# Softmax score banks, probability turns and PE order in the attention head-pair loop

A Trainium2 kernel in Tile, reviewed for correctness before it was run.

## The reference

~~~python
import jax, jax.numpy as jnp
from jax import lax
import numpy as np
D_MODEL = 1024
BATCH = 1
SEQ = 256
DEPTH = 4
GRID_W = 64
CTX_LEN = 256
N_MIXERS = 3
D_FF = 4 * D_MODEL
EPS = 1e-6
GLA_HEADS = 4
GLA_KEY_DIM = D_MODEL // 2
GLA_VAL_DIM = D_MODEL
GLA_DK = GLA_KEY_DIM // GLA_HEADS
GLA_DV = GLA_VAL_DIM // GLA_HEADS
GLA_RANK = 16
GLA_TAU = 16.0
GLA_CHUNK = 64
CONV_WIDTH = 31
CONV_PAD = CONV_WIDTH // 2
ATTN_HEAD_DIM = 64
ATTN_Q_HEADS = D_MODEL // ATTN_HEAD_DIM
ATTN_KV_HEADS = 4
ATTN_GROUP = ATTN_Q_HEADS // ATTN_KV_HEADS
ATTN_Q_DIM = ATTN_Q_HEADS * ATTN_HEAD_DIM
ATTN_KV_DIM = ATTN_KV_HEADS * ATTN_HEAD_DIM
ATTN_BLOCK = 128
ATTN_SCALE = ATTN_HEAD_DIM ** -0.5
ROPE_THETA = 10000.0
N_GLA = (DEPTH + 2) // 3
N_CONV = (DEPTH + 1) // 3
N_ATTN = DEPTH // 3
kernel_name = "hybrid_gla_conformer_gqa_dit_trunk"
def rms_norm(x, g):
    xf = x.astype(jnp.float32)
    y = xf * lax.rsqrt(jnp.mean(xf * xf, axis=-1, keepdims=True) + EPS)
    return (y * g.astype(jnp.float32)).astype(x.dtype)
def layer_norm(x, g, b):
    xf = x.astype(jnp.float32)
    mu = jnp.mean(xf, axis=-1, keepdims=True)
    xc = xf - mu
    y = xc * lax.rsqrt(jnp.mean(xc * xc, axis=-1, keepdims=True) + EPS)
    return (y * g.astype(jnp.float32) + b.astype(jnp.float32)).astype(x.dtype)
def split_heads(t, n):
    B, L, _ = t.shape
    return t.reshape(B, L, n, -1).transpose(0, 2, 1, 3)
def axial_rope_tables(row_idx, col_idx):
    n = ATTN_HEAD_DIM // 4
    inv = ROPE_THETA ** (-jnp.arange(n, dtype=jnp.float32) / n)
    ang = jnp.concatenate([row_idx.astype(jnp.float32)[:, None] * inv,
                           col_idx.astype(jnp.float32)[:, None] * inv], axis=-1)
    return jnp.cos(ang), jnp.sin(ang)
def apply_rope(x, cos, sin):
    half = x.shape[-1] // 2
    cos = cos.astype(x.dtype)
    sin = sin.astype(x.dtype)
    x1, x2 = x[..., :half], x[..., half:]
    return jnp.concatenate([x1 * cos - x2 * sin, x2 * cos + x1 * sin], axis=-1)
def gla_chunk_scan(q, k, v, logg, s0):
    B, H, L, _ = q.shape
    n = L // GLA_CHUNK
    def to_chunks(a):
        return jnp.moveaxis(a.reshape(B, H, n, GLA_CHUNK, a.shape[-1]), 2, 0)
    mask = jnp.tril(jnp.ones((GLA_CHUNK, GLA_CHUNK), dtype=bool))
    def step(s, inp):
        qc, kc, vc, gc = inp
        b = jnp.cumsum(gc, axis=-2)
        b_last = b[..., -1:, :]
        qb = qc * jnp.exp(b)
        kb = kc * jnp.exp(-b)
        a = jnp.where(mask, jnp.einsum('bhid,bhjd->bhij', qb, kb), 0.0)
        o = jnp.einsum('bhid,bhde->bhie', qb, s) + jnp.einsum('bhij,bhje->bhie', a, vc)
        kd = kc * jnp.exp(b_last - b)
        s_new = jnp.exp(b_last[..., 0, :])[..., None] * s + jnp.einsum('bhjd,bhje->bhde', kd, vc)
        return s_new, o
    s_fin, o = lax.scan(step, s0, (to_chunks(q), to_chunks(k), to_chunks(v), to_chunks(logg)))
    o = jnp.moveaxis(o, 0, 2).reshape(B, H, L, v.shape[-1])
    return o, s_fin
def gla_mixer(h_ctx, h_lat, w_in, w_g1, w_g2, b_g, g_head, w_out, need_ctx):
    f32 = jnp.float32
    def project(h):
        z = h @ w_in
        q, k, v, r = jnp.split(z, [GLA_KEY_DIM, 2 * GLA_KEY_DIM, 2 * GLA_KEY_DIM + GLA_VAL_DIM], axis=-1)
        q = split_heads(q, GLA_HEADS).astype(f32) * (GLA_DK ** -0.5)
        k = split_heads(k, GLA_HEADS).astype(f32)
        v = split_heads(v, GLA_HEADS).astype(f32)
        gates = []
        for d in range(2):
            zg = (h @ w_g1[d]) @ w_g2[d] + b_g[d]
            gates.append(split_heads(jax.nn.log_sigmoid(zg.astype(f32)) / GLA_TAU, GLA_HEADS))
        return q, k, v, r, gates[0], gates[1]
    qc, kc, vc, rc, gcf, gcb = project(h_ctx)
    ql, kl, vl, rl, glf, glb = project(h_lat)
    def flip(a):
        return jnp.flip(a, axis=2)
    B = h_lat.shape[0]
    s0 = jnp.zeros((B, GLA_HEADS, GLA_DK, GLA_DV), f32)
    oc_f, s_f = gla_chunk_scan(qc, kc, vc, gcf, s0)
    oc_b, s_b = gla_chunk_scan(flip(qc), flip(kc), flip(vc), flip(gcb), s0)
    ol_f, _ = gla_chunk_scan(ql, kl, vl, glf, s_f)
    ol_b, _ = gla_chunk_scan(flip(ql), flip(kl), flip(vl), flip(glb), s_b)
    def finish(o, r, dtype):
        o = rms_norm(o, g_head)
        o = o.transpose(0, 2, 1, 3).reshape(o.shape[0], o.shape[2], GLA_VAL_DIM).astype(dtype)
        return (o * jax.nn.silu(r)) @ w_out
    y_lat = finish(ol_f + flip(ol_b), rl, h_lat.dtype)
    y_ctx = finish(oc_f + flip(oc_b), rc, h_ctx.dtype) if need_ctx else None
    return y_ctx, y_lat
def conformer_conv(h, w_pw1, b_pw1, w_dw, b_dw, ln_g, ln_b, w_pw2, b_pw2):
    z = h @ w_pw1 + b_pw1
    a, gt = jnp.split(z, 2, axis=-1)
    u = a * jax.nn.sigmoid(gt)
    u = lax.conv_general_dilated(u, w_dw[:, None, :], window_strides=(1,),
                                 padding=[(CONV_PAD, CONV_PAD)],
                                 dimension_numbers=('NWC', 'WIO', 'NWC'),
                                 feature_group_count=D_MODEL) + b_dw
    u = jax.nn.silu(layer_norm(u, ln_g, ln_b))
    return u @ w_pw2 + b_pw2
def sdpa(q, k, v):
    s = jnp.einsum('bkgqd,bksd->bkgqs', q, k).astype(jnp.float32) * ATTN_SCALE
    p = jax.nn.softmax(s, axis=-1).astype(v.dtype)
    return jnp.einsum('bkgqs,bksd->bkgqd', p, v)
def gqa_mixer(h_ctx, h_lat, w_qkv, g_q, g_k, w_out, cos, sin, need_ctx):
    def project(h, rope):
        B, L, _ = h.shape
        z = h @ w_qkv
        q, k, v = jnp.split(z, [ATTN_Q_DIM, ATTN_Q_DIM + ATTN_KV_DIM], axis=-1)
        q = rms_norm(q.reshape(B, L, ATTN_KV_HEADS, ATTN_GROUP, ATTN_HEAD_DIM), g_q).transpose(0, 2, 3, 1, 4)
        k = rms_norm(k.reshape(B, L, ATTN_KV_HEADS, ATTN_HEAD_DIM), g_k).transpose(0, 2, 1, 3)
        v = v.reshape(B, L, ATTN_KV_HEADS, ATTN_HEAD_DIM).transpose(0, 2, 1, 3)
        if rope:
            q = apply_rope(q, cos, sin)
            k = apply_rope(k, cos, sin)
        return q, k, v
    def merge(o):
        B, _, _, L, _ = o.shape
        return o.transpose(0, 3, 1, 2, 4).reshape(B, L, ATTN_Q_DIM) @ w_out
    qc, kc, vc = project(h_ctx, False)
    ql, kl, vl = project(h_lat, True)
    y_ctx = merge(sdpa(qc, kc, vc)) if need_ctx else None
    k_all = jnp.concatenate([kc, kl], axis=2)
    v_all = jnp.concatenate([vc, vl], axis=2)
    B, KV, G, L, hd = ql.shape
    nb = L // ATTN_BLOCK
    qb = jnp.moveaxis(ql.reshape(B, KV, G, nb, ATTN_BLOCK, hd), 3, 0)
    ob = lax.map(lambda qq: sdpa(qq, k_all, v_all), qb)
    ol = jnp.moveaxis(ob, 0, 3).reshape(B, KV, G, L, hd)
    return y_ctx, merge(ol)
def sq_relu_mlp(h, w_in, w_out):
    return jnp.square(jax.nn.relu(h @ w_in)) @ w_out
def setup_inputs(seed: int = 0) -> dict:
    key = jax.random.key(seed)
    ks = iter(jax.random.split(key, 40))
    D = D_MODEL
    def nrm(shape, scale):
        return jax.random.normal(next(ks), shape, jnp.float32) * scale
    return {
        "x": nrm((BATCH, SEQ, D), 1.0),
        "c": nrm((BATCH, D), 1.0),
        "ctx": nrm((BATCH, CTX_LEN, D), 1.0),
        "c_ctx": nrm((D,), 1.0),
        "w_mod": nrm((DEPTH, D, 6 * D), 0.5 * D ** -0.5),
        "b_mod": nrm((DEPTH, 6 * D), 0.01),
        "g_norm_mix": 1.0 + nrm((DEPTH, D), 0.02),
        "g_norm_mlp": 1.0 + nrm((DEPTH, D), 0.02),
        "w_mlp_in": nrm((DEPTH, D, D_FF), D ** -0.5),
        "w_mlp_out": nrm((DEPTH, D_FF, D), D_FF ** -0.5),
        "gla_w_in": nrm((N_GLA, D, 2 * GLA_KEY_DIM + 2 * GLA_VAL_DIM), D ** -0.5),
        "gla_w_g1": nrm((N_GLA, 2, D, GLA_RANK), D ** -0.5),
        "gla_w_g2": nrm((N_GLA, 2, GLA_RANK, GLA_KEY_DIM), GLA_RANK ** -0.5),
        "gla_b_g": nrm((N_GLA, 2, GLA_KEY_DIM), 0.1),
        "gla_g_head": 1.0 + nrm((N_GLA, GLA_DV), 0.02),
        "gla_w_out": nrm((N_GLA, GLA_VAL_DIM, D), GLA_VAL_DIM ** -0.5),
        "conv_w_pw1": nrm((N_CONV, D, 2 * D), D ** -0.5),
        "conv_b_pw1": nrm((N_CONV, 2 * D), 0.01),
        "conv_w_dw": nrm((N_CONV, CONV_WIDTH, D), CONV_WIDTH ** -0.5),
        "conv_b_dw": nrm((N_CONV, D), 0.01),
        "conv_ln_g": 1.0 + nrm((N_CONV, D), 0.02),
        "conv_ln_b": nrm((N_CONV, D), 0.01),
        "conv_w_pw2": nrm((N_CONV, D, D), D ** -0.5),
        "conv_b_pw2": nrm((N_CONV, D), 0.01),
        "attn_w_qkv": nrm((N_ATTN, D, ATTN_Q_DIM + 2 * ATTN_KV_DIM), D ** -0.5),
        "attn_g_q": 1.0 + nrm((N_ATTN, ATTN_HEAD_DIM), 0.02),
        "attn_g_k": 1.0 + nrm((N_ATTN, ATTN_HEAD_DIM), 0.02),
        "attn_w_out": nrm((N_ATTN, ATTN_Q_DIM, D), ATTN_Q_DIM ** -0.5),
    }
def reference(x, c, ctx, c_ctx, w_mod, b_mod, g_norm_mix, g_norm_mlp, w_mlp_in, w_mlp_out,
              gla_w_in, gla_w_g1, gla_w_g2, gla_b_g, gla_g_head, gla_w_out,
              conv_w_pw1, conv_b_pw1, conv_w_dw, conv_b_dw, conv_ln_g, conv_ln_b, conv_w_pw2, conv_b_pw2,
              attn_w_qkv, attn_g_q, attn_g_k, attn_w_out):
    L = x.shape[1]
    rows = L // GRID_W
    row_idx = jnp.repeat(jnp.arange(rows, dtype=jnp.int32), GRID_W)
    col_idx = jnp.tile(jnp.arange(GRID_W, dtype=jnp.int32), rows)
    cos, sin = axial_rope_tables(row_idx, col_idx)
    silu_c = jax.nn.silu(c)
    silu_cc = jax.nn.silu(c_ctx)
    x_lat, x_ctx = x, ctx
    for i in range(DEPTH):
        last = i == DEPTH - 1
        kind = i % N_MIXERS
        j = i // N_MIXERS
        mod_l = (silu_c @ w_mod[i] + b_mod[i])[:, None, :]
        mod_c = (silu_cc @ w_mod[i] + b_mod[i])[None, None, :]
        sh1_l, sc1_l, gt1_l, sh2_l, sc2_l, gt2_l = jnp.split(mod_l, 6, axis=-1)
        sh1_c, sc1_c, gt1_c, sh2_c, sc2_c, gt2_c = jnp.split(mod_c, 6, axis=-1)
        h_l = rms_norm(x_lat, g_norm_mix[i]) * (1.0 + sc1_l) + sh1_l
        h_c = rms_norm(x_ctx, g_norm_mix[i]) * (1.0 + sc1_c) + sh1_c
        if kind == 0:
            y_c, y_l = gla_mixer(h_c, h_l, gla_w_in[j], gla_w_g1[j], gla_w_g2[j], gla_b_g[j],
                                 gla_g_head[j], gla_w_out[j], not last)
        elif kind == 1:
            conv_args = (conv_w_pw1[j], conv_b_pw1[j], conv_w_dw[j], conv_b_dw[j],
                         conv_ln_g[j], conv_ln_b[j], conv_w_pw2[j], conv_b_pw2[j])
            y_l = conformer_conv(h_l, *conv_args)
            y_c = None if last else conformer_conv(h_c, *conv_args)
        else:
            y_c, y_l = gqa_mixer(h_c, h_l, attn_w_qkv[j], attn_g_q[j], attn_g_k[j], attn_w_out[j],
                                 cos, sin, not last)
        x_lat = x_lat + gt1_l * y_l
        h_l = rms_norm(x_lat, g_norm_mlp[i]) * (1.0 + sc2_l) + sh2_l
        x_lat = x_lat + gt2_l * sq_relu_mlp(h_l, w_mlp_in[i], w_mlp_out[i])
        if not last:
            x_ctx = x_ctx + gt1_c * y_c
            h_c = rms_norm(x_ctx, g_norm_mlp[i]) * (1.0 + sc2_c) + sh2_c
            x_ctx = x_ctx + gt2_c * sq_relu_mlp(h_c, w_mlp_in[i], w_mlp_out[i])
    return x_lat
_drawn_inputs = setup_inputs
def setup_inputs(seed=0):
    import zlib
    import numpy as np
    out = dict(_drawn_inputs(seed))
    spreads = {}
    factors = {'g_norm_mix': 5.015,
     'g_norm_mlp': 3.285,
     'gla_b_g': 4.385,
     'gla_g_head': 8.0,
     'conv_b_pw1': 48.187,
     'conv_b_dw': 40.055,
     'conv_ln_g': 52.841,
     'conv_ln_b': 200.0,
     'conv_b_pw2': 64.0,
     'attn_g_q': 27.93,
     'attn_g_k': 31.069}
    for name, (base, spread) in spreads.items():
        noise = np.random.default_rng([zlib.crc32(name.encode()), seed]).standard_normal(out[name].shape)
        drawn = base * np.exp(spread * noise) if base else spread * noise
        out[name] = __import__('jax').numpy.asarray(drawn.astype(out[name].dtype))
    for name, factor in factors.items():
        out[name] = (out[name] * factor).astype(out[name].dtype)
    return out
~~~

## The kernel before

This version passed the check below.

Parts that the change does not touch are left out, as marked.

~~~python
from contextlib import ExitStack
import concourse.bass as bass
import concourse.tile as tile
from concourse import mybir
from concourse._compat import with_exitstack
F32 = mybir.dt.float32
FR = mybir.dt.float32r
U8 = mybir.dt.uint8
ACTF = mybir.ActivationFunctionType
ALU = mybir.AluOpType
AX = mybir.AxisListType
P = 128
D = 1024
KD = 8
T = 512
N_CTX = 256
EPS = 1e-6
CH = 64
TAPS = 31
PAD = 15
N_PAD = 256 + 2 * PAD
HEAD_SCALE = 128.0 ** -0.5
ATT_SCALE = 0.125
TAU = 16.0
EXP_LN = "natural_log_exp_and_others"
C_GMIX, C_GMLP, C_BMOD = 0, 32, 64
C_BG = C_BMOD + 192
C_GH = C_BG + 16
C_BPW1 = C_GH + 4
C_BDW = C_BPW1 + 16
C_LNG = C_BDW + 8
C_LNB = C_LNG + 8
C_BPW2 = C_LNB + 8
C_TAP = C_BPW2 + 8
N_PAR = C_TAP + 8 * TAPS
N_BANK = {"pj": 3, "ox": 1, "w": 2, "nr": 1, "md": 1}
N_BUF = {"raw": 6, "whi": 4, "wlo": 4}
PE_CONV = (3, 4, 5, 6, 7)
PH = 4
BLOCKS = tuple((m, q) for m in (0, -4, -3, -2, -1, 1, 2, 3, 4) for q in range(PH)
               if any(0 <= PH * m + p - q + PAD < TAPS for p in range(PH)))
TZ = T // P
TAPS_AT = (0, 5, 4, 5, 5, 6, 5, 6, 7, 7, 7, 7, 8, 8, 8, 8)
EARLY_CONV = 5
LN_FROM = 6
RATE_GLA = 1.5
GLA_FIRST = (3, 3)
GLA_DENSE = (("q0 k0 q1 k1", "k2 - r0 r1 q2", "- r2 r3 - q3 k3", "r4 r5 r6", "- - r7"),
             ("k0 q0 k1 q1", "r0 - r1 q2 k2", "- r2 r3 k3 q3", "- r4 r5", "r6 r7"))
RATE_V = 0.0
FIRST_ORDER = (0, 2, 1, 3)
FIRST_MORE = 1
FIRST_MODS = 0
RATE_IN = 0.8
RATE_OUT = 1.2
N_ST = 47
TAIL = 3
LAG_T = 2
LAG_O = 1
EV = 5
OX_FROM = 12
ORDER_T = (2, 3, 0, 1)
Q_PARTS = (ORDER_T,)
Q_STEPS = ((-1, 8), (1, 1), (2, 1), (3, 1), (4, 1), (5, 1), (6, 1), (7, 1), (8, 1))
TURN_AT = (0, 1, 2, 3)
PREP_AT = (0, 3, 6, 9)
PREP_LAG = 5
@with_exitstack
def kernel_body(ctx: ExitStack, tc: tile.TileContext, io, out, depth=8):
    nc = tc.nc
    cst = ctx.enter_context(tc.tile_pool(name="cst", bufs=1))
    wp = ctx.enter_context(tc.tile_pool(name="wp", bufs=1))
    ap_ = ctx.enter_context(tc.tile_pool(name="acts", bufs=1))
    sm = ctx.enter_context(tc.tile_pool(name="small", bufs=1))
    pp = ctx.enter_context(tc.tile_pool(name="pp", bufs=1, space=bass.MemoryType.PSUM))
# ... lines 76 to 81 left out
    def behind(ins, earlier, reason="activation tables"):
        tc.add_manual_dep(ins, earlier, mybir.DependencyInfo(mybir.DependencyClass.NoSync, mybir.DependencyReason.DATA),
# ... lines 84 to 97 left out
    def bank(name, tag):
        return pp.tile([P, T], F32, tag=tag, name=name, bufs=N_BANK[tag])
    turn = [0]
    def dense(name="ps"):
        turn[0] += 1
        return bank(name, ("pj", "pj", "pj", "ox")[turn[0] % 4])
    def tmp(name="tmp", w=T):
        return ap_.tile([P, w], F32, tag="tmp", name=name, bufs=4)
    def st(name="st", dt=F32):
        return ap_.tile([P, T], dt, tag="st", name=name, bufs=N_ST)
    hd = st
    x = cst.tile([P, KD, T], F32, name="x")
    cs = cst.tile([P, KD, 32], F32, name="cs")
    par = cst.tile([P, N_PAR], F32, name="par")
    ident = cst.tile([P, P], F32, name="ident")
    ident_r = cst.tile([P, P], FR, name="ident_r")
    ones = cst.tile([P, 1], F32, name="ones")
    avg = cst.tile([P, P], F32, name="avg")
    pick = cst.tile([P, 2, 32], F32, name="pick")
    eps = cst.tile([P, 1], F32, name="eps")
    upper = cst.tile([P, CH], U8, name="upper")
    twice = cst.tile([P, P], F32, name="twice")
    modt = [cst.tile([P, 48, 2], F32, name=f"mod{i}") for i in range(4)]
    amix = [cst.tile([P, 8, 2], F32, name=f"amix{i}") for i in range(4)]
    amlp = [cst.tile([P, 8, 2], F32, name=f"amlp{i}") for i in range(4)]
# ... lines 123 to 138 left out
    def load_late():
        up = sm.tile([P, CH], F32, tag="up", name="up")
# ... lines 141 to 156 left out
    def unit(ap):
        raw = wp.tile([P, 1024], F32, tag="raw", name="raw", bufs=N_BUF["raw"])
# ... lines 159 to 161 left out
        hi = wp.tile([P, 1024], FR, tag="whi", name="whi", bufs=N_BUF["whi"])
        act(out=hi, in_=raw, func=ACTF.Copy)
        lo = wp.tile([P, 1024], FR, tag="wlo", name="wlo", bufs=N_BUF["wlo"])
# ... lines 165 to 177 left out
    def mm3(o, w, wsl, a, cols, first, last):
# ... lines 179 to 182 left out
        mm(out=o, lhsT=wl[:, wsl], rhs=ah[:, cols], start=False, stop=last)
    def project(srcs, acts, streams, done, first=3, extra=0, tail=0, apart=False, then=None):
        cols = span(streams)
        parts = [half(z) for z in streams] if apart else [cols]
# ... lines 187 to 237 left out
    def mod_chunk(i, b, n, k, got, tag):
# ... lines 239 to 241 left out
        raw = wp.tile([P, 1024], F32, tag=tag, name="modraw", bufs=N_BUF[tag])
# ... lines 243 to 246 left out
    def mod_sum(i, b, n, kk, got):
        raw = wp.tile([P, 2, T], F32, tag="raw", name="modraw", bufs=N_BUF["raw"])
        nc.sync.dma_start(out=raw, in_=io["w_mod"][i - 1, b, n, kk])
        if kk == 0:
            got["acc"] = [wp.tile([P, T], F32, tag="macc", name="macc", bufs=4) for _ in range(2)]
# ... lines 252 to 268 left out
    def mod_end(i, b, got, ns=(0, 1)):
# ... lines 270 to 284 left out
        if b == 2:
            mod_gain(amlp[i], i, 4, C_GMLP)
    def mod_steps(i, blocks=(0, 1, 2), tags=("raw",), dve=False):
        steps = []
        for b in blocks:
# ... lines 290 to 305 left out
    def rsqrt(src, n, scale, var=None):
        v = sm.tile([P, 64], F32, tag="rs_v", name="rs_v", bufs=2)[:, 0:n]
        ts(out=v, in0=src, scalar1=scale, scalar2=EPS, op0=ALU.mult, op1=ALU.add)
        r = sm.tile([P, 64], F32, tag="rs_r", name="rs_r", bufs=3)[:, 0:n]
        act(out=r, in_=v, func=ACTF.Ln)
        act(out=r, in_=r, func=ACTF.Exp, scale=-0.5)
        a = sm.tile([P, 64], F32, tag="rs_a", name="rs_a", bufs=2)[:, 0:n]
# ... lines 313 to 329 left out
    squares = {}
    def square(k, zs, alone=False):
        c = span(zs)
        if k == 0:
# ... lines 334 to 344 left out
    def norm(gain, shift, h, z, rs, ks=range(KD)):
        c = half(z)
        for k in ks:
# ... lines 348 to 350 left out
            stt(out=u[:, c], in0=x[:, k, c], scalar=gain[:, k, z:z + 1], in1=rs[:, c],
                op0=ALU.mult, op1=ALU.mult)
            act(out=hi[:, c], in_=u[:, c], func=ACTF.Identity, bias=sh)
            stt(out=lo[:, c], in0=u[:, c], scalar=sh, in1=hi.bitcast(F32)[:, c],
                op0=ALU.add, op1=ALU.subtract)
    nxt = {}
    def normed(n, z, rs=None):
# ... lines 358 to 363 left out
        else:
            norm(amlp[i], modt[i][:, 24:32], nxt["h"], z, rs)
    def out_project(n, srcs, acts, streams, gate, bias=None, **kw):
        def done(m, p, zs):
            if bias is not None:
                c = span(zs)
                t = tmp("biased")
                act(out=t[:, c], in_=p[:, c], func=ACTF.Identity, bias=bias[:, m:m + 1])
                p = t
            residual(m, p, gate, zs)
# ... lines 374 to 410 left out
    def gla(i, j, last, first=None):
# ... lines 412 to 416 left out
        graw = wp.tile([P, 1024], F32, tag="raw", name="graw", bufs=N_BUF["raw"])
        nc.sync.dma_start(out=graw, in_=io["gla_g1"][j])
        gw = [split(graw[:, T * n:T * n + T], st) for n in range(2)]
        zp = bank("z1", "w")
        turn[0] = 1
        def low_rank(z, ks=range(KD), start=0, stop=KD - 1):
            for k in ks:
                w = [g[:, k % 4 * P:k % 4 * P + P] for g in gw[k // 4]]
                a = [v_[:, half(z)] for v_ in h[k]]
                mm(out=zp[:, half(z)], lhsT=w[0], rhs=a[0], start=k == start, stop=False)
                mm(out=zp[:, half(z)], lhsT=w[0], rhs=a[1], start=False, stop=False)
                mm(out=zp[:, half(z)], lhsT=w[1], rhs=a[0], start=False, stop=k == stop)
        def start_with(kk):
            rs, more = first
# ... lines 431 to 436 left out
        def v_group(cg):
# ... lines 438 to 441 left out
            srcs = [io["gla_v"][j, cg, kk] for kk in range(4)]
            if cg == 0 and first:
                project_tm(srcs, h, [range(4)], done, order=FIRST_ORDER, before=start_with)
            elif cg == 0:
# ... lines 446 to 449 left out
        def gate(hh, d, tag="w"):
            got = {}
            bg = par[:, C_BG + 8 * j + 4 * d + hh:C_BG + 8 * j + 4 * d + hh + 1]
            def project_gate():
                m = 4 * d + hh
                got["ps"] = bank("zg", tag)
                mm(out=got["ps"], lhsT=g2w[:, m * P:m * P + P], rhs=z1, start=True, stop=True)
            def parts():
                got["a"], got["m"] = tmp("ga"), tmp("gm")
                act(out=got["a"], in_=got["ps"], func=ACTF.Abs, bias=bg)
                ts(out=got["m"], in0=got["ps"], scalar1=bg, scalar2=0.0, op0=ALU.add, op1=ALU.min)
            def log():
                act(out=got["a"], in_=got["a"], func=ACTF.Exp, scale=-1.0)
                act(out=got["a"], in_=got["a"], func=ACTF.Ln, bias=1.0)
            def add_up():
                m = got["m"]
                tt(out=m, in0=m, in1=got["a"], op=ALU.subtract)
                b = lg[d, hh] = st("lg")
                rev = slice(None) if d == 0 else slice(None, None, -1)
                nc.vector.tensor_tensor_scan(out=b[:, rev], data0=mask, data1=m[:, rev], initial=0.0,
                                             op0=ALU.mult, op1=ALU.add)
            return [project_gate, parts, log, add_up]
        qk, rt, y_of, dirs_of, o_of = {}, {}, {}, {}, {}
        def one(src, zs, done):
            def run():
                ps = bank("one", "pj")
                w = unit(src)
                c = span(zs)
# ... lines 478 to 486 left out
        def r_unit(m):
            def done(ps):
                r = rt[m] = st("r")
                act(out=r[:, qs], in_=ps[:, qs], func=ACTF.Exp, scale=-1.0)
                act(out=r[:, qs], in_=r[:, qs], func=ACTF.Ln, bias=1.0)
                act(out=r[:, qs], in_=r[:, qs], func=ACTF.Exp, scale=-1.0)
                tt(out=r[:, qs], in0=ps[:, qs], in1=r[:, qs], op=ALU.mult)
            return one(io["gla_r"][j, m], qz, done)
# ... lines 495 to 497 left out
        def weave(*threads):
            for n in range(max(len(t) for t in threads)):
                for t in threads:
                    if n < len(t) and t[n] is not None:
                        t[n]()
        def blocks(tl, c, lo=0):
            return tl.rearrange("p (b c t) -> p b c t", c=2, t=CH)[:, lo:, c]
        def prep(hh):
            shared = {}
            def direction(d):
# ... lines 508 to 511 left out
                def decays():
                    got["e"] = hd("e")
                    act(out=got["e"], in_=b, func=ACTF.Exp, scale=1.0 / TAU)
                    act(out=b, in_=b, func=ACTF.Exp, scale=-1.0 / TAU)
                def products():
                    if not shared:
# ... lines 518 to 522 left out
                    eb = sm.tile([P, 8, 1], F32, tag="eb", name="eb", bufs=4)
                    nc.vector.tensor_copy(out=eb, in_=el)
                    got["ebv"] = eb.rearrange("p (b c) o -> p b c o", c=2)
                    got["kb"] = hd("kb")
# ... lines 527 to 530 left out
                def ends():
# ... lines 532 to 539 left out
                    got["dec"] = sm.tile([P, 4], F32, tag="dec", name="dec", bufs=4)
                    tt(out=got["dec"], in0=ebv[:, :, 0, 0], in1=ebv[:, :, 1, 0], op=ALU.mult)
                order = (0, 1, 2, 3) if d == 0 else (1, 0, 3, 2)
                def turn_keys():
                    pt = bank("kxT", "w")
                    for n, bl in enumerate(order[:3]):
                        nc.tensor.transpose(pt[:, n * P:n * P + P], b[:, bl * P:bl * P + P], ident)
                    got["kt"] = hd("kt")
                    act(out=got["kt"][:, 0:3 * P], in_=pt[:, 0:3 * P], func=ACTF.Copy)
                def carry():
                    states, prev = {}, None
                    for n, bl in enumerate(order[:3]):
                        ps = bank("sps", "w")
                        mm(out=ps[:, 0:256], lhsT=got["kt"][:, n * P:n * P + P],
                           rhs=v[bl, hh // 2][:, 256 * (hh % 2):256 * (hh % 2) + 256], start=True, stop=True)
                        s = ap_.tile([P, 256], F32, tag="state", name="state", bufs=12)
                        if prev is None:
                            nc.vector.tensor_copy(out=s, in_=ps[:, 0:256])
                        else:
                            stt(out=s, in0=prev, scalar=got["dec"][:, bl:bl + 1], in1=ps[:, 0:256],
# ... lines 560 to 566 left out
        def core(hh):
            op, at = [], {}
            def inner(bl):
                if not op:
                    op.extend([bank("o0", "nr"), bank("o1", "ox")])
                sh = dirs_of[hh]
                (kf, qxf, _), (kr, qxr, _) = dirs_of[hh, 0], dirs_of[hh, 1]
                a_ps = bank("a", "w")
                t0 = bl * P
                lo_, hi_ = slice(t0, t0 + CH), slice(t0 + CH, t0 + P)
                for w, o0, qf, qr in ((lo_, 0, qxf, sh["qb"]), (hi_, CH, sh["qb"], qxr)):
                    mm(out=a_ps[o0:o0 + CH, o0:o0 + CH], lhsT=kf[:, w], rhs=qf[:, w], start=True, stop=True)
                    mm(out=a_ps[o0:o0 + CH, P:P + CH], lhsT=kr[:, w], rhs=qr[:, w], start=True, stop=True)
                mm(out=a_ps[0:CH, CH:P], lhsT=sh["kd"][:, lo_], rhs=sh["qb"][:, hi_], start=True, stop=True)
                mm(out=a_ps[CH:P, 0:CH], lhsT=sh["kd"][:, hi_], rhs=sh["qb"][:, lo_], start=True, stop=True)
                a = at[bl] = ap_.tile([P, P], F32, tag="a", name="a", bufs=2)
                tt(out=a, in0=a_ps[:, 0:P], in1=twice, op=ALU.mult)
                for o0 in (0, CH):
                    w = slice(o0, o0 + CH)
                    nc.vector.copy_predicated(out=a[w, w], mask=upper[w], data=a_ps[w, P:P + CH])
            def outer(bl):
                (_, qxf, sf), (_, qxr, sr) = dirs_of[hh, 0], dirs_of[hh, 1]
                t0 = bl * P
                for eh in range(2):
# ... lines 591 to 594 left out
                    if hs[0] is not None:
                        seq.append((hs[0][:, sl], qxf[:, t0:t0 + P]))
                    if hs[1] is not None:
                        seq.append((hs[1][:, sl], qxr[:, t0:t0 + P]))
                    for n, (l_, r_) in enumerate(seq):
                        mm(out=o, lhsT=l_, rhs=r_, start=n == 0, stop=n == len(seq) - 1)
            def evac():
                o_of[hh] = [wp.tile([P, T], F32, tag="macc", name="o", bufs=4) for _ in range(2)]
                for eh in range(2):
                    act(out=o_of[hh][eh][:, qs], in_=op[eh][:, qs], func=ACTF.Copy)
            def step(n):
# ... lines 606 to 610 left out
                return run
            return [step(n) for n in range(len(oblk) + 1)] + [evac]
        def finish(hh):
            got = {}
            def squares_():
                got["sq"] = []
                for eh in range(2):
                    sq = tmp("osq")
                    act(out=sq[:, qs], in_=o_of[hh][eh][:, qs], func=ACTF.Square)
                    got["sq"].append(sq)
                tt(out=sq[:, qs], in0=got["sq"][0][:, qs], in1=sq[:, qs], op=ALU.add)
                got["s"] = sums([sq], oblk)
# ... lines 623 to 639 left out
        g2w, g2l = unit(io["g2w"][j])
        nc.vector.tensor_copy(out=g2w[64:P], in_=g2l[64:P])
        mask = st("mask")
        nc.vector.memset(mask, 1.0)
        nc.vector.memset(mask.rearrange("p (c t) -> p c t", t=CH)[:, :, 0:1], 0.0)
        z1 = st("z1", FR)
        act(out=z1, in_=zp, func=ACTF.Copy)
        for o in (32, 96):
            tt(out=z1[o:o + 32], in0=zp[o:o + 32], in1=z1.bitcast(F32)[o:o + 32], op=ALU.subtract)
        weave(*[[None] * n + gate(hh, d, tag) for n, (hh, d, tag) in
                enumerate(((0, 0, "w"), (0, 1, "w"), (1, 0, "nr"), (1, 1, "ox")))])
        v_group(1)
        weave(units_of(GLA_DENSE[j][0]),
# ... lines 653 to 665 left out
    def conv(i):
        h = nxt.pop("h")
        cv, us, ut = {}, {}, {}
        def glu(c, between):
            got = {}
            def done(n, p, zs):
# ... lines 672 to 675 left out
                else:
                    sg = tmp("sg")
                    act(out=sg, in_=p, func=ACTF.Sigmoid, bias=par[:, C_BPW1 + 8 + c:C_BPW1 + 9 + c])
                    us[c] = o = st("u")
                    a, g = got["a"], sg
# ... lines 681 to 685 left out
            if c == 0:
                project([io["conv_pw1"][c], io["conv_pw1"][8 + c]], h, (0, 1), done, first=2, apart=True)
            else:
                ws = [unit(io["conv_pw1"][8 * n + c]) for n in range(2)]
                for n, w in enumerate(ws):
                    p = dense()
                    for k in range(KD):
                        mm3(p, w, slice(k * P, k * P + P), h[k], slice(0, T), k == 0, k == KD - 1)
# ... lines 694 to 697 left out
        def on_dve(c):
            def step(n, w):
                s = w - PAD
                lo, hi = max(0, -s), min(N_CTX, N_CTX - s)
                tap = par[:, C_TAP + c * TAPS + w:C_TAP + c * TAPS + w + 1]
                if n == 0:
                    cv[c] = st("cv")
                    ts(out=cv[c], in0=us[c], scalar1=tap, scalar2=bias_of(c), op0=ALU.mult, op1=ALU.add)
                else:
                    a3, u3 = [t.rearrange("p (z t) -> p z t", z=2) for t in (cv[c], us[c])]
                    stt(out=a3[:, :, lo:hi], in0=u3[:, :, lo + s:hi + s], scalar=tap, in1=a3[:, :, lo:hi],
                        op0=ALU.mult, op1=ALU.add)
            return [lambda n=n, w=w: step(n, w) for n, w in enumerate(taps)]
        def regroup(c):
            ut[c] = st("ut")
            for g in range(4):
                for j in range(PH):
# ... lines 715 to 717 left out
                    else:
                        nc.vector.tensor_copy(out=o, in_=u)
        def on_pe(c):
            got = {}
            def step(k):
                if k == 0:
                    got["ps"] = bank("cvps", "w")
                o4 = got["ps"].rearrange("p (z s j) -> p j z s", z=2, j=PH)
                u4 = ut[c].rearrange("p (g z s) -> p g z s", g=4, z=2)
                some = range(TZ * k, min(TZ * k + TZ, len(BLOCKS)))
                tz = st("tz")
                loads["taps"] = nc.sync.dma_start(
                    out=tz[:, 0:P * len(some)], in_=io["conv_tz"][PE_CONV.index(c), k, :, 0:P * len(some)]).ins.name
                for n in some:
                    m, q = BLOCKS[n]
                    lo, hi = max(0, -m), min(P // 2, P // 2 - m)
                    for g in range(4):
                        r = slice(32 * g, 32 * g + 32)
                        o = n % TZ * P + 32 * g
                        mm(out=o4[r, q, :, lo:hi], lhsT=tz[:, o:o + 32], rhs=u4[:, g, :, lo + m:hi + m],
                           start=n == 0, stop=n == len(BLOCKS) - 1)
                if some[-1] == len(BLOCKS) - 1:
                    cv[c] = st("cv")
                    if c < LN_FROM:
                        act(out=cv[c], in_=got["ps"], func=ACTF.Identity, bias=bias_of(c))
                    else:
                        stt(out=cv[c], in0=got["ps"], scalar=bias_of(c), in1=ln["k"], op0=ALU.add, op1=ALU.subtract)
# ... lines 745 to 756 left out
        def total(ps, t, first, last):
            for n, b in enumerate(blocks):
                mm(out=ps[:, n:n + 1], lhsT=t[:, b * P:b * P + P], rhs=ones, start=first and n == 0,
                   stop=last and n == 3)
        def column(name):
            return sm.tile([P, 4], F32, tag="ln_" + name, name="ln_" + name, bufs=1)
# ... lines 763 to 770 left out
        def early_mean():
            ps = bank("sums", "md")
            total(ps, ln["first"], True, True)
            k_col = column("k")
            ts(out=k_col, in0=ps[:, 0:4], scalar1=0.25 / P, scalar2=None, op0=ALU.mult)
            ln["cols"] = k_col
        def early_rows():
# ... lines 778 to 788 left out
        with tc.manual_schedule(engines={mybir.EngineType.PE, mybir.EngineType.SP}):
# ... lines 790 to 809 left out
            for f in pend:
                f()
            s2, s1 = bank("lnsq", "w"), bank("sums", "md")
            total(s1, rest, True, False)
            total(s2, ln["sq"], True, False)
            for c in range(LN_FROM, KD):
                total(s1, cv[c], False, c == KD - 1)
                total(s2, sq[c], False, c == KD - 1)
            m, v, q, power = column("m"), column("v"), column("q"), column("power")
            nc.vector.memset(power, -0.5)
            ts(out=m, in0=s1[:, 0:4], scalar1=1.0 / D, scalar2=None, op0=ALU.mult)
            tt(out=q, in0=m, in1=m, op=ALU.mult)
            ts(out=v, in0=s2[:, 0:4], scalar1=1.0 / D, scalar2=EPS, op0=ALU.mult, op1=ALU.add)
            tt(out=v, in0=v, in1=q, op=ALU.subtract)
            nc.gpsimd.tensor_tensor(out=v, in0=v, in1=power, op=ALU.pow)
# ... lines 825 to 827 left out
        for c in range(KD):
            tt(out=cv[c], in0=cv[c], in1=m_row, op=ALU.subtract)
            tt(out=cv[c], in0=cv[c], in1=r_row, op=ALU.mult)
            for o in (y[c][0], cv[c]):
                act(out=o, in_=cv[c], func=ACTF.Silu, scale=par[:, C_LNG + c:C_LNG + c + 1],
                    bias=par[:, C_LNB + c:C_LNB + c + 1])
            tt(out=y[c][1], in0=cv[c], in1=y[c][0].bitcast(F32), op=ALU.subtract)
        load_table(EXP_LN)
        loads["before"] = loads["taps"]
        out_project(2 * i, [io["conv_pw2"][m] for m in range(8)], y, (0, 1), modt[i][:, 16:24],
                    bias=par[:, C_BPW2:C_BPW2 + 8], first=4)
        loads["before"] = None
    def attn(i):
        h = nxt.pop("h")
        gqk = sm.tile([P, 2, 64], F32, name="gqk")
        nc.sync.dma_start(out=gqk, in_=io["gqk"])
        ts(out=gqk[:, 0], in0=gqk[:, 0], scalar1=ATT_SCALE, scalar2=None, op0=ALU.mult)
        rope = sm.tile([P, 2, 2, 32], F32, name="rope")
        nc.sync.dma_start(out=rope, in_=io["rope"])
        ropeg = st("ropeg").rearrange("p (x a t e) -> p x a t e", x=2, a=2, t=2)
        for a in range(2):
            for t in range(2):
                for hf in range(2):
                    o, w = slice(32 * hf, 32 * hf + 32), slice(32 - 32 * hf, 64 - 32 * hf)
                    tt(out=ropeg[:, 0, a, t, o], in0=gqk[:, a, o], in1=rope[:, 0, t], op=ALU.mult)
                    stt(out=ropeg[:, 1, a, t, o], in0=gqk[:, a, w], scalar=-1.0 if hf == 0 else 1.0,
                        in1=rope[:, 1, t], op0=ALU.mult, op1=ALU.mult)
        q2, k2, kl = {}, [st("k2", FR) for _ in range(4)], [st("kl", FR) for _ in range(4)]
        vt = {}
        def wave(items):
            n = len(items[0])
            for step in range(len(items) + n - 1):
                for m, stages in enumerate(items):
                    if 0 <= step - m < n:
                        stages[step - m]()
        def heads(a, n, t, ps, late=False):
            got = {}
            w = n * 64
            def load():
                if late:
                    got["src"] = wp.tile([P, 1024], F32, tag="raw", name="q1", bufs=N_BUF["raw"])[:, 0:T]
# ... lines 869 to 871 left out
            def squares_():
                ss = sm.tile([P, 8], F32, tag="ss", name="ss", bufs=2)[:, 0:n]
                sq = tmp("qsq")[:, 0:w]
                act(out=sq, in_=got["src"][:, 0:w], func=ACTF.Square)
                nc.vector.tensor_reduce(out=ss, in_=sq.rearrange("p (h e) -> p h e", e=64), axis=AX.X, op=ALU.add)
                got["ss"] = ss
            def root():
# ... lines 879 to 896 left out
        def turned(src, name, n=4):
            tp = pp.tile([P, T], FR, tag="w", name=name, bufs=N_BANK["w"])
            for c in range(n):
                nc.tensor.transpose(tp[:, c * P:c * P + P], src[:, c * P:c * P + P], ident_r)
            return tp
        def prep_kv(t, ps):
            got, stages = heads(1, 4, t, ps)
            def parts():
                vt[t] = ap_.tile([P, 256], F32, tag="state", name="vt", bufs=12)
                nc.vector.tensor_copy(out=vt[t], in_=got["src"][:, 256:512])
                hi, lo = st("khi", FR), st("klo", FR)
                h4, l4 = [v_.rearrange("p (h z e) -> p h z e", z=2, e=64) for v_ in (hi, lo)]
# ... lines 909 to 912 left out
                def turn_k():
                    for src_, dst in ((hi, k2), (lo, kl)):
                        tp = turned(src_, "kT")
                        for c, d in enumerate(dst):
                            evac(d[:, t * P:t * P + P], tp[:, c * P:c * P + P])
                turns.append(turn_k)
            return stages + [parts]
        def prep_q(cg, t, ps, late=False):
            got, stages = heads(0, 8, t, ps, late)
            def parts():
                qs = []
                for g in range(2):
# ... lines 925 to 927 left out
                    tt(out=q4[:, :, 1 - g], in0=got["q"][:, 4 * g:4 * g + 4], in1=q4.bitcast(F32)[:, :, g],
                       op=ALU.subtract)
                    qs.append(q)
                def turn_q():
                    for g, q in enumerate(qs):
                        tp = turned(q, "qT")
                        q2[2 * cg + g, t] = st("q2", FR)
                        evac(q2[2 * cg + g, t], tp)
                turns.append(turn_q)
            return stages + [parts]
        turns = []
        def turn_next():
            if turns:
                turns.pop(0)()
        def q_steps(cg):
            ws, got = [], {}
            def step(t, kk):
                if not got:
                    ws.extend(unit(io["attn_qkv"][cg, n]) for n in range(4))
                if kk == 0:
                    got[t] = bank("q1", "ox")
                wh, wl = ws[kk]
                tok = slice(t * P, t * P + P)
                for i in range(2):
                    k = 2 * kk + i
                    ah, al = h[k]
                    sl = slice(i * T, i * T + T)
                    mm(out=got[t], lhsT=ah[:, tok], rhs=wh[:, sl], start=k == 0, stop=False)
                    mm(out=got[t], lhsT=al[:, tok], rhs=wh[:, sl], start=False, stop=False)
                    mm(out=got[t], lhsT=ah[:, tok], rhs=wl[:, sl], start=False, stop=k == KD - 1)
                if kk == 3:
                    got[t] = prep_q(cg, t, got[t], True)
                    got[t].pop(0)()
            return [lambda t=t, kk=kk: step(t, kk) for t in ORDER_T for kk in range(4)], got
        ev = [0]
        def evac(dst, src):
            ev[0] += 1
            if ev[0] % EV:
                act(out=dst, in_=src, func=ACTF.Copy)
            else:
                nc.vector.tensor_copy(out=dst, in_=src)
        project_tm([io["attn_qkv"][2, kk] for kk in range(4)], h, [(0, 1), (2, 3)],
                   lambda tiles, ps: wave([prep_kv(t, ps[t]) for t in tiles]))
        fill.extend([turn_next] * 4)
        rate[0] = 1
        project_tm([io["attn_qkv"][0, kk] for kk in range(4)], h, Q_PARTS,
                   lambda tiles, ps: wave([prep_q(0, t, ps[t]) for t in tiles]))
        drain()
        later, src1 = q_steps(1)
        y = []
        def scores(hp, t):
            nk = 2 if t < 2 else 4
            kv = hp // 2
            sc = [dense("sc") if 4 * hp + ORDER_T.index(t) >= OX_FROM else bank("sc", "pj") for _ in range(2)]
            for b in range(2):
                q = q2[kv, t][:, (2 * (hp % 2) + b) * P:(2 * (hp % 2) + b) * P + P]
                mm(out=sc[b][:, 0:nk * P], lhsT=q, rhs=k2[kv][:, 0:nk * P], start=True, stop=False)
                mm(out=sc[b][:, 0:nk * P], lhsT=q, rhs=kl[kv][:, 0:nk * P], start=False, stop=True)
            ps = []
            for b in range(2):
                s = sc[b][:, 0:nk * P]
                mx = sm.tile([P, 1], F32, tag="mx", name="mx", bufs=8)
                nc.vector.tensor_reduce(out=mx, in_=s, axis=AX.X, op=ALU.max, negate=True)
                p = st("p")[:, 0:nk * P]
                den = sm.tile([P, 1], F32, tag="den", name="den", bufs=8)
                act(out=p, in_=s, func=ACTF.Exp, bias=mx, accum_out=den)
                nc.vector.reciprocal(out=den, in_=den)
                ts(out=p, in0=p, scalar1=den, scalar2=None, op0=ALU.mult)
                ps.append(p)
            return ps
        def turned_p(ps, t):
            nk = 2 if t < 2 else 4
            pts = []
            for p in ps:
                tp = bank("pTp", "w")
                for c in range(nk):
                    nc.tensor.transpose(tp[:, c * P:c * P + P], p[:, c * P:c * P + P], ident)
                pT = st("pT")
                evac(pT[:, 0:nk * P], tp[:, 0:nk * P])
                pts.append(pT)
            return pts
        def values(pts, hp, t, o):
            nk = 2 if t < 2 else 4
            kv = hp // 2
            for c in range(nk):
                for b in range(2):
                    mm(out=o[64 * b:64 * b + 64, t * P:t * P + P], lhsT=vt[c][:, kv * 64:kv * 64 + 64],
                       rhs=pts[b][:, c * P:c * P + P], start=c == 0, stop=c == nk - 1)
        scored, turned_ = [], []
        def turn_scores():
            hp, t, o, ps = scored.pop(0)
            turned_.append((hp, t, o, turned_p(ps, t)))
        def add_values():
            hp, t, o, pts = turned_.pop(0)
            values(pts, hp, t, o)
            if t == ORDER_T[-1]:
                y.append(split(o, st))
        plan = {n: [] for n in range(-1, 33)}
        for n, count in Q_STEPS:
            plan[n] += [later.pop(0) for _ in range(count)]
        for n, f in zip(TURN_AT, range(4)):
            plan[n].append(turn_next)
        for t, n in zip(ORDER_T, PREP_AT):
            for m in range(4):
                plan[n + m].append(lambda t=t: src1[t].pop(0)())
            plan[n + PREP_LAG].append(turn_next)
        for f in plan[-1]:
            f()
        with tc.manual_schedule(engines={mybir.EngineType.PE}):
            for hp in range(8):
                o = bank("o", ("nr", "md")[hp % 2])
                for n, t in enumerate(ORDER_T):
                    for f in plan[4 * hp + n]:
                        f()
                    scored.append((hp, t, o, scores(hp, t)))
                    if len(turned_) >= LAG_O:
                        add_values()
                    if len(scored) > LAG_T:
                        turn_scores()
            while scored or turned_:
                if turned_:
                    add_values()
                if scored:
                    turn_scores()
        out_project(2 * i, [io["attn_out"][m] for m in range(8)], y, (0, 1), modt[i][:, 16:24])
    parts = [{"tag": "md"}, {"tag": "nr"}]
    start = [[lambda n=n, k=k: mod_chunk(0, 0, n, k, parts[n], staging[k % 4]) for k in range(KD)]
             + [lambda n=n: mod_end(0, 0, parts[n], (n,))] for n in range(2)]
    for f in start[0][:FIRST_MODS]:
        f()
    load_x()
    for k in range(KD):
        square(k, (0, 1))
    rows = st("rows")
    for z in range(2):
        act(out=rows[:, half(z)], in_=norm_rows(z)[:, half(z)], func=ACTF.Copy)
    for f in start[0][FIRST_MODS:]:
        f()
    def more(kk):
        if kk == FIRST_ORDER[FIRST_MORE]:
            for f in start[1]:
                f()
    load_late()
    steps = [
        lambda: gla(0, 0, False, (rows, more)), lambda: mlp(0), lambda: conv(1), lambda: mlp(1),
        lambda: attn(2), lambda: mlp(2), lambda: gla(3, 1, True), lambda: mlp(3, (1,)),
    ]
    for n in range(depth):
        if n == 0:
            fill.extend(mod_steps(0, (1, 2)))
        if n in (1, 3, 5) and depth > n + 1:
            fill.extend(mod_steps((n + 1) // 2, dve=True))
        rate[0] = RATE_GLA
        steps[n]()
        if n % 2 == 0:
            drain()
    for k in range(KD):
        nc.sync.dma_start(out=out[k], in_=x[:, k, N_CTX:T] if depth == 8 else x[:, k])
def layout(inputs):
    import numpy as np
    f = {k: np.asarray(v) for k, v in inputs.items()}
    assert all(v.dtype == np.float32 for v in f.values())
    def units(w):
# ... lines 1091 to 1096 left out
    a = {}
    xt = np.concatenate([f["ctx"][0], f["x"][0]], axis=0).T
    a["xt"] = xt.reshape(KD, P, T)
    cs = np.zeros((P, KD, 32), np.float32)
# ... lines 1101 to 1104 left out
    a["par"] = np.concatenate(
        [cols(f[n]) for n in ("g_norm_mix", "g_norm_mlp", "b_mod", "gla_b_g", "gla_g_head", "conv_b_pw1",
                              "conv_b_dw", "conv_ln_g", "conv_ln_b", "conv_b_pw2")] + [taps], axis=1)
    a["ident"] = np.eye(P, dtype=np.float32)
    w, r = f["conv_w_dw"][0].reshape(TAPS, KD, 4, 32), np.arange(32)
    tz = np.zeros((len(PE_CONV), len(BLOCKS), PH, 32, 4, 32), np.float32)
    for n, c in enumerate(PE_CONV):
        for b, (m, q) in enumerate(BLOCKS):
            for p in range(PH):
                t = PH * m + p - q + PAD
                if 0 <= t < TAPS:
                    tz[n, b, p, r, :, r] = w[t, c].T
    tz = tz.reshape(len(PE_CONV), len(BLOCKS), P, P)
    tz = np.concatenate([tz, np.zeros((len(PE_CONV), -tz.shape[1] % TZ, P, P), np.float32)], axis=1)
    a["conv_tz"] = tz.reshape(len(PE_CONV), -1, TZ, P, P).transpose(0, 1, 3, 2, 4).reshape(len(PE_CONV), -1, P, T)
    jj, ii = np.meshgrid(np.arange(P) % CH, np.arange(CH), indexing="ij")
# ... lines 1121 to 1145 left out
    ang = np.concatenate([(pos // 64).astype(np.float32)[:, None] * inv,
                          (pos % 64).astype(np.float32)[:, None] * inv], axis=-1)
    a["rope"] = np.stack([np.cos(ang), np.sin(ang)]).astype(np.float32).reshape(2, 2, P, 32).transpose(2, 0, 1, 3)
    return {k: np.ascontiguousarray(v) for k, v in a.items()}
def kernel(**inputs):
# ... lines 1151 to 1153 left out
    arrays = layout(inputs)
    nc = bacc.Bacc("TRN2", target_bir_lowering=False, num_devices=1)
    io = {k: nc.dram_tensor(f"in_{k}", v.shape, mybir.dt.from_np(v.dtype), kind="ExternalInput").ap()
          for k, v in arrays.items()}
    out = nc.dram_tensor("out_xt", (KD, P, 256), F32, kind="ExternalOutput").ap()
# ... lines 1159 to 1163 left out
~~~

## The change

For the context query tiles, which see only 256 keys, the two heads of a pair now share one PSUM bank, one reduction, one reciprocal, one probability tile and one turned copy. The latent tiles keep one bank per head. The PE program takes the query tiles of a head pair in groups, so that several scores are issued before the older tiles are turned and multiplied by the values. This should cut the count of small instructions and evacuations and give PE more independent work between dependent steps.

~~~diff
--- before.py
+++ after.py
@@ -977,35 +977,42 @@
         y = []
         def scores(hp, t):
             nk = 2 if t < 2 else 4
             kv = hp // 2
-            sc = [dense("sc") if 4 * hp + ORDER_T.index(t) >= OX_FROM else bank("sc", "pj") for _ in range(2)]
+            at_end = 4 * hp + ORDER_T.index(t) >= OX_FROM
+            banks = [dense("sc") if at_end else bank("sc", "pj") for _ in range(nk // 2)]
+            sc = [banks[b] if nk == 4 else banks[0][:, 256 * b:256 * b + 256] for b in range(2)]
             for b in range(2):
                 q = q2[kv, t][:, (2 * (hp % 2) + b) * P:(2 * (hp % 2) + b) * P + P]
-                mm(out=sc[b][:, 0:nk * P], lhsT=q, rhs=k2[kv][:, 0:nk * P], start=True, stop=False)
-                mm(out=sc[b][:, 0:nk * P], lhsT=q, rhs=kl[kv][:, 0:nk * P], start=False, stop=True)
+                mm(out=sc[b], lhsT=q, rhs=k2[kv][:, 0:nk * P], start=True, stop=False)
+                mm(out=sc[b], lhsT=q, rhs=kl[kv][:, 0:nk * P], start=False, stop=True)
             ps = []
-            for b in range(2):
-                s = sc[b][:, 0:nk * P]
-                mx = sm.tile([P, 1], F32, tag="mx", name="mx", bufs=8)
-                nc.vector.tensor_reduce(out=mx, in_=s, axis=AX.X, op=ALU.max, negate=True)
-                p = st("p")[:, 0:nk * P]
-                den = sm.tile([P, 1], F32, tag="den", name="den", bufs=8)
-                act(out=p, in_=s, func=ACTF.Exp, bias=mx, accum_out=den)
-                nc.vector.reciprocal(out=den, in_=den)
-                ts(out=p, in0=p, scalar1=den, scalar2=None, op0=ALU.mult)
+            for bk in banks:
+                heads_ = 4 // nk
+                w = nk * P
+                s3 = bk.rearrange("p (h k) -> p h k", h=heads_)
+                mx = sm.tile([P, 2], F32, tag="mx", name="mx", bufs=8)
+                nc.vector.tensor_reduce(out=mx[:, 0:heads_], in_=s3, axis=AX.X, op=ALU.max, negate=True)
+                p = st("p")
+                den = sm.tile([P, 2], F32, tag="den", name="den", bufs=8)
+                for n in range(heads_):
+                    act(out=p[:, n * w:n * w + w], in_=bk[:, n * w:n * w + w], func=ACTF.Exp, bias=mx[:, n:n + 1],
+                        accum_out=den[:, n:n + 1])
+                nc.vector.reciprocal(out=den[:, 0:heads_], in_=den[:, 0:heads_])
+                for n in range(heads_):
+                    ts(out=p[:, n * w:n * w + w], in0=p[:, n * w:n * w + w], scalar1=den[:, n:n + 1], scalar2=None,
+                       op0=ALU.mult)
                 ps.append(p)
             return ps
         def turned_p(ps, t):
-            nk = 2 if t < 2 else 4
             pts = []
             for p in ps:
                 tp = bank("pTp", "w")
-                for c in range(nk):
+                for c in range(4):
                     nc.tensor.transpose(tp[:, c * P:c * P + P], p[:, c * P:c * P + P], ident)
                 pT = st("pT")
-                evac(pT[:, 0:nk * P], tp[:, 0:nk * P])
-                pts.append(pT)
+                evac(pT, tp)
+                pts += [pT] if t >= 2 else [pT[:, 0:256], pT[:, 256:512]]
             return pts
         def values(pts, hp, t, o):
             nk = 2 if t < 2 else 4
             kv = hp // 2
@@ -1035,15 +1042,22 @@
             f()
         with tc.manual_schedule(engines={mybir.EngineType.PE}):
             for hp in range(8):
                 o = bank("o", ("nr", "md")[hp % 2])
-                for n, t in enumerate(ORDER_T):
-                    for f in plan[4 * hp + n]:
-                        f()
-                    scored.append((hp, t, o, scores(hp, t)))
-                    if len(turned_) >= LAG_O:
+                pairs = [(0, 1), (2, 3)] if 4 * hp >= OX_FROM else [(0,), (1,), (2, 3)]
+                for group in pairs:
+                    for n in group:
+                        for f in plan[4 * hp + n]:
+                            f()
+                    for n in group:
+                        t = ORDER_T[n]
+                        scored.append((hp, t, o, scores(hp, t)))
+                    due, full = len(turned_), len(scored) > LAG_T + 1 and scored[0][1] >= 2
+                    if full:
+                        turn_scores()
+                    for _ in range(due):
                         add_values()
-                    if len(scored) > LAG_T:
+                    while len(scored) > LAG_T:
                         turn_scores()
             while scored or turned_:
                 if turned_:
                     add_values()
~~~

## The check

The check is the build for the chip, then a run in the instruction-level simulator with its race detector on. The run must end, and the outputs must be finite and agree with the reference within bounds. The ways it can end:

A. it passes
B. a data race: two accesses to the same memory (SBUF, PSUM or DRAM) that nothing orders, a PSUM bank conflict among them
C. a semaphore race: a wait that different increments can meet, or an increment or clear that is not ordered with a wait and can change what the wait sees
D. deadlock or hang: instructions wait on each other for ever, whether the build finds the cycle, the simulator stops, or the run times out
E. NaN or inf turns up in an output or on the way
F. wrong values: finite, but they differ from the reference by more than the check allows
G. a read of memory that was never written or still holds another tile's data, or an access out of bounds
H. the build refuses the kernel: no space, an operand or instruction that the hardware rules do not allow, or a check of the builder such as low-precision accumulation
I. the chip stops the program with an error

## The review, before the run

**Shared score bank (t < 2).** `banks` has `nk // 2` entries: one for `nk` 2, two for `nk` 4. With one bank, `sc[b]` is columns 256b to 256b+255. The loop issues both matmuls of head 0, the second with `stop=True`, before head 1's `start=True`. Head 1 clears the bank's written bits, but by the Trainium skill's PSUM page the data stays, and no later matmul accumulates on head 0. PE is under `manual_schedule`, so the order holds. `inner` and `values` already open several finished groups in one bank. The reduce reads all 512 columns, and all are written in both cases.

**Softmax.** `heads_ = 4 // nk` is 1 or 2 and `w` is 512 or 256, so `s3` covers the bank exactly. `mx[:, 0:heads_]`, `accum_out=den[:, n:n+1]` and the reciprocal over `0:heads_` touch only written columns. The unused second column for latent tiles is never read. Each half of `p` gets its own bias and divisor. The arithmetic per element is unchanged.

**Turning.** For t < 2 the blocks 0, 1 of `p` are head 0 and 2, 3 are head 1. `pT[:, 0:256], pT[:, 256:512]` restores two entries, and `values` indexes `pts[b]` with c < 2. For t >= 2 there are two tiles of four blocks. All 512 columns of `tp` are written before `evac(pT, tp)`.

**Queue trace.**
- hp 0 ends with `scored` = [0,1] and `turned_` = [2,3].
- hp 1 and 2: the first group adds 2', 3' and turns 0'. The second adds 0' and turns 1'. In the last group `full` holds (length 4, front t = 2): it turns 2, adds 1', then turns 3.
- hp >= 3: the first group adds 2', 3' and turns 0', 1'. The second turns 2, adds 0', 1', then turns 3.
- `due` is taken before the early turn, so nothing just turned is added at once.
- Everything is FIFO, so `t == ORDER_T[-1]` is still the last value written to `o`. The tail loop empties both lists.

**Plan steps.** They still run in rising order. `q2[0..1, t]` is turned at plan 0 to 3, before or at its first use. `q2[2..3, t]` is complete by plan 14 and needed from 16. `src1` lists exist before they are popped.

**PSUM slots, in code order.**
- pj and ox: a `scores` call needs at most two banks, and their readers (DVE, ACT) are in the same call. The last q1 step is plan 8, so ox is free from index 12.
- w: each turned bank is evacuated before the next is made.
- nr and md: o(hp−1) is split before o(hp) is first written.

**`st` slots (47).** The visible base is 33: h 16, k2/kl 8, ropeg 1, eight q/q2. After the hp 0 group (2,3) it is 41: six more p/pT and two second-half q tiles. At n = 4, two p tiles make 43, the same as the old peak. The last q pass then frees h four tiles a step from plan 5. Around hp 3 the p/pT peak grows to 10, but the total is near 32. An order executed as written never runs out.

**Other space.** `mx` and `den` grow from 4 to 8 bytes a partition, eight buffers each: at most 64 bytes more in total.

**Ordering across engines.** Exp waits for the reduce through `mx`, and the scaling waits for the reciprocal. The next bank user waits for both readers. These are ordinary tile dependencies with no manual semaphore.

**Least trusted place.** `dense` is now called 30 times in the loop instead of 40, so the pj/ox rotation leaves attention shifted by two for `out_project` and `mlp(2)`. Any four consecutive calls still give three pj and one ox, and no such bank is live when attention ends. `gla` resets `turn[0] = 1`. The body of `project` is not shown, so a dependence on phase cannot be wholly excluded.

Chances: A 92%, B 1%, C 0.5%, D 3%, E 0.5%, F 1%, G 0.5%, H 1%, I 0.5%.

Forecast: A

## The result

The version passed the check. It also gave the right result on a Trainium2 chip.

## Which parts matter

Each of these was run through the same check:

- the change without its part at lines 981 to 995 (from `sc = [dense("sc") if 4 * hp + ORDER_T.index(t) >= OX_FROM else bank("s`) of the kernel before: was refused by the build ("IndexError: slice (Some(256), Some(384), None) for dimension 1 is out of range [0, 256] for [128, 256] /   line 1079, in <lambda>: lambda: attn(2), lambda: mlp(2), lambda: gla(3, 1, True), lambda: mlp(3, (1,)), /   line 1052, in attn: turn_scores()")
- the change without its part at lines 999 to 999 (from `nk = 2 if t < 2 else 4`) of the kernel before: passed the check

## Why

The version passed the check and gave the right result on a Trainium2 chip. The reasons below are read from the code, except where a run is named.

**Two heads in one score bank.** For t < 2, `banks` has one entry and `sc[b]` is 256 columns of it. Both matmuls of head 0, ending with `stop=True`, come before the `start=True` of head 1, and PE is under `manual_schedule`. The Trainium skill's page "PSUM — Partial Sum Buffer" says that a starting matmul clears the written-bits of the whole bank in the quadrants it writes, but not the data. Head 0 is finished by then, so its sums stay. Had the loop issued both `k2` products before both `kl` products, head 0's second matmul would have found its bits clear and replaced its sum with the `kl` part alone. That slip was not run.

**Readers of that bank.** One `tensor_reduce` over `s3` reads all 512 columns, so it waits for both heads' matmuls. Each Exp takes its bias from `mx`, so ACT begins to read only after the reduce. Matmul, reduce and Exp follow one another on the bank. Only whole columns that were written are read: `heads_ * w` is 512 in both cases.

**Layout from scores to values.** Three places must agree on a 512-column `p`: `p = st("p")`, `for c in range(4)`, and `pts += [pT] if t >= 2 else [pT[:, 0:256], pT[:, 256:512]]`. A run bears this out. With the old `scores` and the new `turned_p`, the build refused with "IndexError: slice (Some(256), Some(384), None) for dimension 1 is out of range [0, 256] for [128, 256]". The old `p` was cut to 256 columns for t < 2, and block c = 2 starts past it. Had `pts` held one entry for t < 2, `pts[b]` in `values` would have failed at b = 1; not run.

**The dropped `nk` line.** With `nk = 2 if t < 2 else 4` put back into `turned_p` the kernel still passed, since nothing there reads `nk` any longer. Its removal is tidying.

**The new queue order.** `scored` and `turned_` are popped from the front everywhere. Counting from hp 0: after the group (2, 3), tiles 2 and 3 are turned and 0 and 1 remain scored. In hp 1 the three groups add 2 and 3, then 0, then 1 of hp 0. From hp 3 the first group adds two and the second adds two. Tile 1 is thus always the last added to its `o`, which `if t == ORDER_T[-1]:` needs before `split(o, st)`. The loop `while scored or turned_:` empties the rest. Adding tile 1 before another tile would have let `split` read columns not yet written; not run.

**Output banks.** The values of hp begin in the first group of hp + 1 (those of hp 7 in the final loop), after the last values of hp − 1 and their `split` were issued in hp. `nr` and `md` alternate and are free in time.

**What is not settled.** No run isolates the loop's grouping, `full` or `due`. Taking `due` after the early turn would only add a just-turned tile sooner, by this reading. The peak of `st` slots was counted only by hand; the pass shows that 47 suffice, not how many are spare. `project` is partly left out, so the effect of the shifted `dense` rotation rests on the pass.

## On a chip

The Trainium skill's page "PSUM — Partial Sum Buffer" says that two engines on one bank and quadrant at once raise an error, and that written-bits persist from whatever ran before, so the bit state left by an earlier kernel is something a simulator pass may leave open; the check's race detector already looks for accesses that nothing orders, PSUM bank conflicts among them. The chip run reported above gave the right result, which speaks for that run. The code leaves little to chance in the score banks, because each group opens with `start=True`, the reduce waits for both heads and each Exp waits for `mx`.

## The review in hindsight

The forecast was right. Two steps decided it: the order of starts and stops in the shared bank, and the full queue trace through hp 0, hp 1 and 2, and hp >= 3, which showed tile 1 last in every `o`. The check of the 512-column layout was also sound, and the refused partial version shows how tightly `scores` and `turned_p` depend on each other.

One supporting remark holds for `inner`, where each group is one matmul, but for `values` it needs a limit. The review said that `inner` and `values` "already open several finished groups in one bank". In `values` the loop over c is outside the loop over b, so the two heads' groups are open at the same time. They are safe because `o[64 * b:64 * b + 64, ...]` puts them in different quadrants. That is no precedent for two groups on the same 128 partitions; the precedent inside `values` is only between tiles, where each is finished before the next. The main argument did not need the remark.

The review also did not say that the single whole-bank reduce keeps DVE from reading head 0 while PE writes head 1.

## What to carry to other kernels

When two accumulation groups that each open with `start=True` are packed into one PSUM bank and share a 32-partition quadrant, check that each group ends before the next one starts, because a start clears the written-bits of the whole bank in its quadrants. When a tile's width changes, follow it through every consumer: here the turned loop and the producer had to change together, and the new turned loop without the new producer was refused by the build. A plain number left without a reader, like `nk` in `turned_p`, can be kept or dropped freely, as the run with `nk` restored shows.
